# A change to a kernel

A Trainium2 kernel in raw Bass. Each change is traced through the code before it is run; then its result is given, and at the end why.

## The inputs

From the reference program:

~~~python
D_MODEL = 1024
BATCH = 1
SEQ = 512
DEPTH = 1
GRID_W = 64
CTX_LEN = 256
EPS = 1e-6
NA_HEADS = 8
HEAD_DIM = 64
NA_WIDTH = NA_HEADS * HEAD_DIM
NA_ROWS = 8
NA_COLS = 16
ROPE_THETA = 10000.0
SSD_HEADS = 8
SSD_HEAD_DIM = 64
SSD_WIDTH = SSD_HEADS * SSD_HEAD_DIM
SSD_GROUPS = 2
SSD_STATE = 128
SSD_CONV = 3
SSD_CHUNK = 128
GN = SSD_GROUPS * SSD_STATE
XBC_WIDTH = SSD_WIDTH + 2 * GN
MIX_WIDTH = NA_WIDTH + SSD_WIDTH
IN_WIDTH = 3 * NA_WIDTH + SSD_WIDTH + XBC_WIDTH + 2 * SSD_HEADS
D_FF = 2816
FFN_CONV = 3
DEPTH_2 = 2
N_META = 16
ATT_BLOCK = 128
ATT_HEADS = 16
ATT_HEAD_DIM = 64
DN_HEADS = 8
DN_HEAD_DIM = 128
DN_CONV = 4
DN_CHUNK = 64
FFN_DIM = 2816
N_ATTN_LAYERS = (DEPTH_2 + 1) // 2
N_DN_LAYERS = DEPTH_2 // 2
ATT_HD = ATT_HEADS * ATT_HEAD_DIM
DN_HD = DN_HEADS * DN_HEAD_DIM
ATT_IN = 4 * ATT_HD + ATT_HEADS
DN_IN = 4 * DN_HD + 2 * DN_HEADS
NEG = -1e30
_drawn_inputs = setup_inputs
def setup_inputs(seed=0):
    out = dict(first_inputs(seed))
    for name, value in second_inputs(seed + 1).items():
        if name != "x":
            out[name + "_2"] = value
    return out
def setup_inputs(seed=0):
    import zlib
    import numpy as np
    out = dict(_drawn_inputs(seed))
    spreads = {}
    factors = {'rpb': 3.511, 'ssd_conv_b': 7.49, 'ssd_d': 4.266, 'ffn_conv_b': 8.0}
    for name, (base, spread) in spreads.items():
        noise = np.random.default_rng([zlib.crc32(name.encode()), seed]).standard_normal(out[name].shape)
        drawn = base * np.exp(spread * noise) if base else spread * noise
        out[name] = __import__('jax').numpy.asarray(drawn.astype(out[name].dtype))
    for name, factor in factors.items():
        out[name] = (out[name] * factor).astype(out[name].dtype)
    return out
~~~

## The kernel

This version passes the check below. Parts that the changes do not touch are left out, as marked.

~~~python
from collections import deque, namedtuple
from contextlib import ExitStack
import numpy as np
import concourse.bass as bass
from concourse import mybir
F = mybir.dt.float32
R = mybir.dt.float32r
ALU = mybir.AluOpType
ACT = mybir.ActivationFunctionType
AX = mybir.AxisListType
D = 1024
KD = D // 128
S = 512
# ... lines 14 to 61 left out
    def at(self, sem, *event):
        return self.value[(sem, *event)]
    def up(self, sem, *event):
        self.sent[sem] += 1
        assert self.value[(sem, *event)] >= self.sent[sem], (sem, event)
        return self.handles[sem]
# ... lines 68 to 70 left out
    def up(self):
        self.n += 1
        return self.sem
# ... lines 74 to 76 left out
    def wait_ge(self, sem, value):
        if self.met.get(sem.name, 0) < value:
            self.eng.wait_ge(sem, value)
            self.met[sem.name] = value
# ... lines 81 to 89 left out
def program(nc, io):
    ctx = ExitStack()
    with ctx:
        handles = {n: ctx.enter_context(nc.semaphore(n)) for n in SEMS}
        sig = Signals(handles)
        at, up = sig.at, sig.up
# ... lines 96 to 100 left out
        ps = [ctx.enter_context(nc.psum_tensor(f"ps{i}", [128, 512], F)) for i in range(8)]
        MUL, ADD, SUB = ALU.mult, ALU.add, ALU.subtract
# ... lines 103 to 110 left out
        def put(kind, *ix, banks=0, of=4):
            plan.append((kind, *ix))
            if banks:
                banks_at[(kind, *ix)] = [next_bank(rings[of]) for _ in range(banks)]
            for name in SIGNALS.get(kind, "").split():
                sem, _, tag = name.partition("/")
                sig.mark(sem, kind, *ix, *([tag] if tag else []))
# ... lines 118 to 235 left out
        state = {"load": 0, "raw": 0, "cut": 0}
# ... lines 237 to 243 left out
        def cut_to(j, use):
            while state["cut"] <= j and state["raw"] < len(stream):
                kind, i = stream[state["raw"]]
# ... lines 247 to 259 left out
        def flush(before=1 << 30, now=1 << 30, spare=0):
# ... lines 261 to 512 left out
        ready_at = {}
        def sync_load(sp, w):
            def load(r):
                kind, i = stream[r]
# ... lines 517 to 535 left out
        def scalar_cut(ac, w):
            def cut(j):
# ... lines 538 to 541 left out
                elif slot_of[j] > 3:
                    w.wait_ge(s.lo_pool, at("lo_pool", "gated", 7))
# ... lines 544 to 546 left out
        def low_cut(eng, w, name):
            def cut(j):
# ... lines 549 to 552 left out
                eng.tensor_tensor(wl[slot_of[j]][:, 0:kc, :], raw[r % NRAW][:, 0:kc, :],
                                  wh[slot_of[j]][:, 0:kc, :].bitcast(F), SUB).then_inc(up(name, "cut", j), 1)
# ... lines 555 to 584 left out
        s1 = ExitStack()
# ... lines 586 to 696 left out
        def front_tensor(pe, w, held, free):
            def turn_x(i):
# ... lines 699 to 701 left out
                for h, b in enumerate(bank("turn_x", i)):
# ... lines 703 to 706 left out
                    ins.then_inc(up("turned", "turn_x", i, str(h)), 1)
# ... lines 708 to 735 left out
        def front_scalar(ac, w):
            def turn_x(i):
# ... lines 738 to 744 left out
                for h, b in enumerate(bank("turn_x", i)):
                    w.wait_ge(s.turned, at("turned", "turn_x", i, str(h)))
                    view = ps[b][:, 0:4 * n].rearrange("p (j n) -> p j n", j=4)
                    ac.activation(dst[:, 4 * h:4 * h + 4, t0:t0 + n], view,
                                  ACT.Copy).then_inc(up("copied", "turn_x", i, str(h)), 1)
# ... lines 750 to 768 left out
        def front_vector(dv, w, st):
# ... lines 770 to 795 left out
            def low1(c, x):
# ... lines 797 to 799 left out
                dv.scalar_tensor_tensor(out=hl[:, c, a:a + n], in0=sqb[i][:, 0:n], scalar=mod[:, c, g:g + 1],
                                        in1=hh[:, c, a:a + n].bitcast(F), op0=ADD,
                                        op1=SUB).then_inc(up("lo_dve", "low1", c, x), 1)
# ... lines 803 to 820 left out
        def front_gpsimd(po, w, st):
            def mod_(n):
# ... lines 823 to 830 left out
                po.tensor_tensor(x[:, 0:4, :], x[:, 0:4, :], x[:, 4:8, :], ADD).then_inc(st.up(), 1)
                w.wait_ge(st.sem, st.n)
                po.tensor_tensor(x[:, 0:2, :], x[:, 0:2, :], x[:, 2:4, :], ADD).then_inc(st.up(), 1)
# ... lines 834 to 858 left out
        otm = vflat[:, 0:2048].rearrange("p (m n) -> p m n", m=4)
# ... lines 860 to 940 left out
        def first_tensor(pe, w, held, free):
# ... lines 942 to 979 left out
            def na_turn(u):
                for e, b in enumerate(bank("na_turn", u)):
                    held(b)
                    w.wait_ge(s.exped, at("exped", "na_scores", u, str(e)))
# ... lines 984 to 986 left out
                    ins.then_inc(up("turned", "na_turn", u, str(e)), 1)
# ... lines 988 to 1006 left out
        def softplus_exp(ac, w, a, b, *of):
            w.wait_ge(s.sp_in, at("sp_in", *of, "0"))
            ac.activation(b, a, ACT.Exp).then_inc(up("sp_out", *of, "0"), 1)
# ... lines 1010 to 1016 left out
        def softplus_one(dv, w, a, b, exped, *of):
            w.wait_ge(s.sp_out, at("sp_out", *exped, "0"))
# ... lines 1019 to 1036 left out
        def first_scalar(ac, w):
# ... lines 1038 to 1087 left out
            def na_scores(u):
                for e in range(2):
                    i = 2 * u + e
                    x = sco[i % NSC]
                    w.wait_ge(s.maxed, at("maxed", "na_scores", u, str(e)))
                    ac.activation(x[:, :], x[:, :], ACT.Exp, bias=mx[:, i % 8:i % 8 + 1],
                                  accum_out=rs[:, i % 8:i % 8 + 1]).then_inc(up("exped", "na_scores", u, str(e)), 1)
            def na_turn(u):
                for e, b in enumerate(bank("na_turn", u)):
                    w.wait_ge(s.turned, at("turned", "na_turn", u, str(e)))
                    if u:
                        w.wait_ge(s.weighed, at("weighed", "na_values", u - 1))
                    ac.activation(pts[e], ps[b][:, :], ACT.Copy).then_inc(up("copied", "na_turn", u, str(e)), 1)
            def na_values(u):
# ... lines 1102 to 1104 left out
                ac.activation(otm[:, m, 128 * j:128 * j + 128], ps[b][:, 128:256],
# ... lines 1106 to 1110 left out
        def first_vector(dv, w, st):
# ... lines 1112 to 1140 left out
            def zero_pads():
                w.wait_ge(s.lo_dve, at("lo_dve", "low1", KD - 1, "c"))
# ... lines 1143 to 1154 left out
            def na_scores(u):
                w.wait_ge(s.scored, at("scored", "na_scores", u))
                w.wait_ge(s.biased, at("biased", "na_scores", u))
                for e, b in enumerate(bank("na_scores", u)):
                    i = 2 * u + e
                    x = sco[i % NSC]
                    if i >= NSC:
                        w.wait_ge(s.turned, at("turned", "na_turn", (i - NSC) // 2, str((i - NSC) % 2)))
# ... lines 1163 to 1166 left out
                    dv.tensor_reduce(mx[:, i % 8:i % 8 + 1], x[:, :], AX.X, ALU.max,
                                     negate=True).then_inc(up("maxed", "na_scores", u, str(e)), 1)
            def na_turn(u):
                w.wait_ge(s.exped, at("exped", "na_scores", u, "1"))
                dv.reciprocal(rs[:, 2 * u % 8:2 * u % 8 + 2], rs[:, 2 * u % 8:2 * u % 8 + 2]).then_inc(up("scaled", "na_turn", u), 1)
            def na_values(u):
                m, j = divmod(u, 4)
                b, = bank("na_values", u)
                o = otm[:, m, 128 * j:128 * j + 128]
                w.wait_ge(s.copied, at("copied", "na_values", u))
                dv.tensor_tensor(o, o, ps[b][:, 0:128], MUL).then_inc(up("scaled", "na_values", u), 1)
            return {"rope": rope, "dt_turn": dt_turn, "softplus": softplus_, "zero_pads": zero_pads, "conv": conv,
                    "na_scores": na_scores, "na_turn": na_turn, "na_values": na_values}
        def first_gpsimd(po, w, st):
            def na_scores(u):
# ... lines 1182 to 1185 left out
                for e in range(2):
                    if u >= 2:
                        w.wait_ge(s.maxed, at("maxed", "na_scores", u - 2, str(e)))
                    ins = po.tensor_tensor(bias[:, 2 * (u % 2) + e, :], rel[:, e, x0:x0 + 256], mask[:, j, :], ADD)
                ins.then_inc(up("biased", "na_scores", u), 1)
            return {"na_scores": na_scores}
        mh = ml = None
        sa.close()
        sa = ExitStack()
        mh = sbt(sa, "mh", [128, KD, S], R)
        ml = sbt(sa, "ml", [128, KD, S], R)
# ... lines 1197 to 1201 left out
        x1 = [qT[:, 2 * i:2 * i + 2, :] for i in range(2)]
# ... lines 1203 to 1209 left out
        Cs = [sbt(sb_, f"Cs{i}", [128, 512]) for i in range(4)]
# ... lines 1211 to 1213 left out
        s1.close()
# ... lines 1215 to 1221 left out
        fhl = sbt(sa, "fhl", [128, KD, S], R)
        fh = sbt(sa, "fh", [128, 8, S], R)
        fl = sbt(sa, "fl", [128, 8, S], R)
        gp = [sbt(sa, f"gp{i}", [128, S + 2]) for i in range(2)]
        gy = [sbt(sa, f"gy{i}", [128, S]) for i in range(2)]
# ... lines 1227 to 1236 stand in the diff
            "gp_zero": "pool_x", "fconv": "conved act_fn", "glu": "hi_set lo_dve",
        })
        def put_prep(u):
# ... lines 1240 to 1245 stand in the diff
            for k in ks:
# ... lines 1247 to 1258 stand in the diff
                            lambda m: [("scaled", "yout", 7, "b")], lambda m: "sq_dve",
                            [("biased", "na_scores", 15)])
        NORM_SSD = root_of(S, rstd[:, 0:S], ("sq_dve", "square", SQ_SSD, 3), 1.0 / 512, rstd[:, 0:S])
        for m in range(4):
            put_square(SQ_SSD, m)
        wo_j = first_of("wo")
# ... lines 1265 to 1272 left out
        def put_mixs_low(m):
            put("mixs_low", m)
            sig.mark("lo_pool" if m % 2 else "lo_dve", "mixs_low", m)
        for m in range(4):
            put("mixs", m)
            if m:
                put_mixs_low(m - 1)
# ... lines 1280 to 1286 stand in the diff
                          lambda m: "sq_dve" if m == KD - 1 else "sq_pool", [("normed", "mixs", 3)])
        NORM_1 = root_of(S, rstd[:, 0:S], ("sq_dve", "square", SQ_1, KD - 1), 1.0 / D, rstd[:, 0:S])
        down_j = first_of("down1", 2)
        SQ_2 = square_sum(S, rstd[:, 0:S], lambda m: xl[m], lambda m: [("took_d", "take", down_j + m)],
                          lambda m: "sq_dve" if m == KD - 1 else "sq_pool", [("normed", "norm2", KD - 1)])
# ... lines 1292 to 1297 left out
        gemm(("wo",), lambda j, m: put_square(SQ_1, m), tail=True, done=2)
# ... lines 1299 to 1305 left out
        put("gp_zero")
        def feed_up1(c):
            if c is not None and c < KD:
                put("norm2", c)
                take_sqb(("lo_dve", "low2", c), "norm2", c)
# ... lines 1311 to 1323 left out
        def by_rows(x):
            return x.rearrange("p (r w) -> p r w", w=64)
        def by_columns(x):
            return x.rearrange("p (w r) -> p r w", r=8)
# ... lines 1328 to 1333 left out
        def scan_tensor(pe, w, held, free):
            def rates1():
                b, b2 = bank("rates1")
# ... lines 1337 to 1339 left out
                w.wait_ge(s.scaled, at("scaled", "steps1"))
                pe.matmul(v[:, :, 0:8], C("upper"), dA[:, :, 0:8], start=True, stop=True)
                pe.matmul(v[:, :, 8:16], C("lower"), dA[:, :, 8:16], start=True,
                          stop=True).then_inc(up("multiplied", "rates1", "cum"), 1)
                pe.matmul(ps[b2][:, 0:96].rearrange("p (c h) -> p c h", h=16), C("ones"), dA[:, :, :], start=True,
                          stop=True).then_inc(up("multiplied", "rates1", "tot"), 1)
                free[b] = [(s.scaled, at("scaled", "rates1", "pos"))]
                free[b2] = [(s.exped, at("exped", "rates1", "cd"))]
            def turn_s(c):
                b, b2 = bank("turn_s", c)
# ... lines 1350 to 1353 left out
                ins.then_inc(up("turned", "turn_s", c, "0"), 1)
# ... lines 1355 to 1358 left out
                ins.then_inc(up("turned", "turn_s", c, "1"), 1)
                free[b] = [(s.copied, at("copied", "turn_s", c, "0"))]
                free[b2] = [(s.copied, at("copied", "turn_s", c, "1"))]
            def state_(k):
                d, c, _ = STATES[k]
                b, = bank("state", k)
                held(b)
                name = "pool_x" if d else "scaled"
                w.wait_ge(handles[name], at(name, "state", k))
                w.wait_ge(s.copied, at("copied", "turn_s", c, "1"))
# ... lines 1369 to 1371 left out
                ins.then_inc(up("multiplied", "state", k), 1)
                free[b] = [(s.h_run, at("h_run", "run", k))]
            def prep(u):
                c, g = divmod(u, 2)
                b, *bs = bank("prep", u)
                held(b)
                w.wait_ge(s.act_fn, at("act_fn", "silu_x", 1))
                pe.matmul(ps[b][:, 0:128], xbc[:, 4 + g, TOK[c]:TOK[c] + 128], xbc[:, 6 + g, TOK[c]:TOK[c] + 128],
                          start=True, stop=True).then_inc(up("multiplied", "prep", u, "cb"), 1)
                free[b] = [(s.scaled, at("scaled", "prep", u, "cb"))]
                for d, b in enumerate(bs):
                    held(b)
                    for e in range(4):
                        hd = 8 * d + 4 * g + e
# ... lines 1386 to 1398 stand in the diff
                    o = ps[b][64 * (e % 2):64 * (e % 2) + 64, 128 * (e // 2):128 * (e // 2) + 128]
                    hd = 4 * g + e
                    for d in range(2):
                        x = 2 * (u % 2) + d
                        pe.matmul(o, x1[c % 2][:, d, 64 * hd:64 * hd + 64], Ms[x][:, 128 * e:128 * e + 128],
                                  start=d == 0, stop=False)
                        ins = pe.matmul(o, Hst[:, d, c, 64 * hd:64 * hd + 64], Cs[x][:, 128 * e:128 * e + 128],
                                        start=False, stop=d == 1)
                ins.then_inc(up("weighed", "yout", u), 1)
                free[b] = [(s.scaled, at("scaled", "yout", u, "a1"))]
            return {"rates1": rates1, "turn_s": turn_s, "state": state_, "prep": prep, "yout": yout}
        def scan_scalar(ac, w):
            def mix(m):
                w.wait_ge(s.scaled, at("scaled", "na_values", 4 * m + 3))
                w.wait_ge(s.mm_done, at("mm_done", end_of("z") - 1))
                ac.activation(by_rows(mh[:, m, 0:S]), by_columns(otm[:, m, :]),
                              ACT.Copy).then_inc(up("hi_set", "mix", m), 1)
            def steps1():
                w.wait_ge(s.vec_in, 16)
                ac.activation(small[:, 16:32], col("a_log", 0, 16), ACT.Exp).then_inc(up("act_fn", "steps1"), 1)
            def rates1():
                v = ps[bank("rates1")[1]][:, 0:96].rearrange("p (c h) -> p c h", h=16)
                w.wait_ge(s.scaled, at("scaled", "rates1", "raw"))
                ac.activation(cdec[:, :, :], v, ACT.Exp).then_inc(up("exped", "rates1", "cd"), 1)
                ac.activation(wend[:, :, :], wend[:, :, :], ACT.Exp).then_inc(up("exped", "rates1", "we"), 1)
            def turn_s(c):
                b, b2 = bank("turn_s", c)
                w.wait_ge(s.turned, at("turned", "turn_s", c, "0"))
# ... lines 1427 to 1433 stand in the diff
                    for e in range(4):
# ... lines 1435 to 1446 stand in the diff
            def norm2(c):
                i, _ = sqb_at["norm2", c]
                w.wait_ge(s.normed, at("normed", "norm2", c))
                ac.activation(fhh[:, c, :], sqb[i][:, 0:S], ACT.Identity, bias=mod[:, SH2 + c, 0:1],
                              scale=1.0).then_inc(up("hi_set", "norm2", c), 1)
            def take_up1(j):
# ... lines 1453 to 1457 left out
                w.wait_ge(s.pool_x, at("pool_x", "gp_zero"))
# ... lines 1459 to 1463 left out
                ac.activation(gy[f % 2][:, :], gy[f % 2][:, :], ACT.Silu).then_inc(up("act_fn", "fconv", f), 1)
            def glu(f):
                g = next(i for i, (g0, gn) in enumerate(GROUPS) if f < g0 + gn)
                j = first_of("up1", g) + 2 * (f - GROUPS[g][0]) + 1
                w.wait_ge(s.took_d, at("took_d", "take", j))
# ... lines 1469 to 1481 stand in the diff
                dv.scalar_tensor_tensor(out=dA[:, :, :], in0=dts[:, :, :], scalar=-1.0,
                                        in1=small[:, 16:32].unsqueeze(1).broadcast_to([128, 6, 16]), op0=MUL,
                                        op1=MUL).then_inc(up("scaled", "steps1"), 1)
            def rates1():
                v = [ps[b][:, 0:96].rearrange("p (c h) -> p c h", h=16) for b in bank("rates1")]
                w.wait_ge(s.multiplied, at("multiplied", "rates1", "cum"))
                dv.tensor_scalar(ncum[:, :, :], v[0], -1.0, None, MUL).then_inc(up("scaled", "rates1", "neg"), 1)
                dv.tensor_copy(cumc[:, :, :], v[0]).then_inc(up("scaled", "rates1", "pos"), 1)
                w.wait_ge(s.multiplied, at("multiplied", "rates1", "tot"))
                w.wait_ge(s.scaled, at("scaled", "rates1", "neg"))
                dv.tensor_tensor(wend[:, :, :], v[1], ncum[:, :, :], ADD).then_inc(up("scaled", "rates1", "raw"), 1)
                w.wait_ge(s.exped, at("exped", "rates1", "we"))
                dv.tensor_tensor(wend[:, :, :], wend[:, :, :], dts[:, :, :],
                                 MUL).then_inc(up("scaled", "rates1", "we"), 1)
            def state_(k):
# ... lines 1497 to 1499 left out
                w.wait_ge(s.copied, at("copied", "turn_s", c, "0"))
                w.wait_ge(s.scaled, at("scaled", "rates1", "we"))
                if k >= 4:
                    w.wait_ge(s.multiplied, at("multiplied", "state", k - 4))
                dv.tensor_tensor(heads(xw[k % 4][:, :]), heads(xtm[:, c, :]), over(wend[:, c, 0:8], 64),
                                 MUL).then_inc(up("scaled", "state", k), 1)
            def run(k):
                d, c, first = STATES[k]
                b, = bank("state", k)
                if first:
                    w.wait_ge(s.multiplied, at("multiplied", "state", k))
                    dv.tensor_copy(Hrun[:, d, :], ps[b][:, :]).then_inc(up("h_run", "run", k), 1)
# ... lines 1512 to 1515 left out
                w.wait_ge(s.h_run, at("h_run", "run", k - 2))
                w.wait_ge(s.exped, at("exped", "rates1", "cd"))
                dv.tensor_tensor(heads(now), heads(was), over(cdec[:, c, 8 * d:8 * d + 8], 64), MUL).then_inc(st.up(), 1)
                w.wait_ge(st.sem, st.n)
                w.wait_ge(s.multiplied, at("multiplied", "state", k))
                dv.tensor_tensor(now, now, ps[b][:, :], ADD).then_inc(up("h_run", "run", k), 1)
            def prep(u):
                c, g = divmod(u, 2)
# ... lines 1524 to 1530 stand in the diff
                for d, b in enumerate(bs):
# ... lines 1532 to 1553 stand in the diff
                w.wait_ge(s.weighed, at("weighed", "yout", u))
                w.wait_ge(s.act_fn, at("act_fn", "silu_z"))
                if u:
                    w.wait_ge(s.scaled, at("scaled", "yout", u - 1, "b"))
                for j in range(2):
                    m = 2 * g + j
                    dv.scalar_tensor_tensor(out=yt[:, j, :], in0=xbc[:, m, TOK[c]:TOK[c] + 128], scalar=col("ssd_d", m),
                                            in1=ps[b][:, 128 * j:128 * j + 128], op0=MUL,
                                            op1=ADD).then_inc(up("scaled", "yout", u, f"a{j}"), 1)
                dst = zs[:, 2 * g:2 * g + 2, 128 * c:128 * c + 128]
                w.wait_ge(s.scaled, at("scaled", "yout", u, "a1"))
                dv.tensor_tensor(dst, dst, yt[:, :, :], MUL).then_inc(up("scaled", "yout", u, "b"), 1)
            def mixs(m):
                w.wait_ge(s.rstd_a, at("rstd_a", "spread", NORM_SSD))
                w.wait_ge(s.scaled, at("scaled", "yout", 7, "b"))
                w.wait_ge(s.squared, at("squared", "square", SQ_SSD, 3))
                dv.scalar_tensor_tensor(out=zs[:, m, :], in0=zs[:, m, :], scalar=col("ssd_norm_w", m),
                                        in1=rstd[:, 0:S], op0=MUL, op1=MUL).then_inc(up("normed", "mixs", m), 1)
            def mixs_low(m):
                if m % 2 == 0:
                    w.wait_ge(s.hi_set, at("hi_set", "mixs", m))
                    w.wait_ge(s.normed, at("normed", "mixs", m))
                    dv.tensor_tensor(ml[:, 4 + m, :], zs[:, m, :], mh[:, 4 + m, :].bitcast(F),
                                     SUB).then_inc(up("lo_dve", "mixs_low", m), 1)
            def take_gated(j):
                p = panels[j]
                n = p.m if p.stage == "wo" else 24 + p.m
# ... lines 1581 to 1600 left out
            def low2(c):
# ... lines 1602 to 1604 left out
                dv.scalar_tensor_tensor(out=fhl[:, c, :], in0=sqb[i][:, 0:S], scalar=mod[:, SH2 + c, 0:1],
                                        in1=fhh[:, c, :].bitcast(F), op0=ADD,
                                        op1=SUB).then_inc(up("lo_dve", "low2", c), 1)
            def fconv(f):
# ... lines 1609 to 1612 left out
                if f >= 2:
                    w.wait_ge(s.hi_set, at("hi_set", "glu", f - 2))
                    w.wait_ge(s.lo_dve, at("lo_dve", "glu", f - 2))
# ... lines 1616 to 1629 left out
                dv.tensor_tensor(gy[f % 2][:, :], gy[f % 2][:, :], evac(j)[0][0],
                                 MUL).then_inc(up("took_d", "take", j), 1)
            def glu(f):
                g = next(i for i, (g0, gn) in enumerate(GROUPS) if f < g0 + gn)
                k = f - GROUPS[g][0]
                w.wait_ge(s.hi_set, at("hi_set", "glu", f))
# ... lines 1636 to 1642 stand in the diff
            def x1_(c):
                i = c % 2
                w.wait_ge(s.copied, at("copied", "turn_s", c, "0"))
                if c >= 2:
                    w.wait_ge(s.weighed, at("weighed", "yout", 2 * (c - 2) + 1))
                for d in range(2):
                    ins = po.tensor_tensor(heads(x1[i][:, d, :]), heads(xtm[:, c, :]),
                                           over(dts[:, c, 8 * d:8 * d + 8], 64), MUL)
                ins.then_inc(up("pool_x", "x1", c), 1)
            def state_(k):
                d, c, _ = STATES[k]
                if not d:
                    return
                w.wait_ge(s.copied, at("copied", "turn_s", c, "0"))
                w.wait_ge(s.scaled, at("scaled", "rates1", "we"))
                if k >= 4:
# ... lines 1659 to 1672 stand in the diff
                    po.tensor_tensor(ml[:, 4 + m, :], zs[:, m, :], mh[:, 4 + m, :].bitcast(F),
                                     SUB).then_inc(up("lo_pool", "mixs_low", m), 1)
            def gp_zero():
# ... lines 1676 to 1682 stand in the diff
        s1 = ExitStack()
        acc0 = sbt(s1, "acc0", [128, KD, L])
        hh0 = sbt(s1, "hh0", [128, KD, L], R)
        hl0 = sbt(s1, "hl0", [128, KD, L], R)
        sa = ExitStack()
# ... lines 1688 to 1723 left out
        s1.close()
        s1 = ExitStack()
        with ExitStack() as st:
            spent = [sbt(st, f"dspent{i}", [128, 8, L], R) for i in range(2)][1]
        dk = sbt(s1, "dk", [128, 8, L])
        dv_ = sbt(s1, "dv", [128, 8, L])
# ... lines 1730 to 1755 left out
        fhh1 = sbt(s1, "fhh1", [128, KD, L], R)
        fhl1 = sbt(s1, "fhl1", [128, KD, L], R)
        for got, to in zip(ffn_and_slots(1), (ffn, wide_at)):
            to.append(got)
        outb = [sbt(s1, f"outb{i}", [128, D]) for i in range(4)]
        s1.close()
# ... lines 1762 to 1789 left out
        def x_done(q, c):
            return ("pool_x" if on_pool(q, c) else "step_x", "x", q, c)
        def put_x(q, c):
# ... lines 1793 to 1795 left out
            sig.mark("pool_x" if on_pool(q, c) else "step_x", "x", q, c)
# ... lines 1797 to 1838 left out
        SIGNALS.update({
            "high": "hi_set", "low": "lo_dve", "rowsq": "squared", "rows": "summed", "ffn_zero": "pool_x",
            "uconv0": "copied conved act_fn", "uconv1": "copied conved normed hi_set lo_pool",
        })
        def conv_ffn(n, a, q):
# ... lines 1844 to 1861 left out
            ready_at[up_] = lambda p, k: [("lo_dve", "low", a, k)]
            ready_at[down] = lambda p, k: [("lo_pool", "uconv1", n, GROUPS[p.group][0] + k)]
        KEYS = tiles_of(L)
        P_AT = [0, 528, 928, 1200, 1344]
        ASPLIT = [(0, 0, 16), (1, 0, 144), (2, 0, 272), (3, 0, 400), (4, 0, 400), (4, 400, 128)]
        BSPLIT = [(0, 0, 264), (0, 264, 264), (1, 128, 400), (2, 256, 272), (3, 384, 144), (4, 512, 16)]
        SIGNALS.update({
            "log_gates": "turned scaled sp_in/0 sp_out/0", "gates_log": "sp_in/1 sp_out/1", "gates_end": "sp_done",
            "cumulated": "turned copied/0 copied/1 scaled", "split_c": "turned hi_set copied lo_dve",
# ... lines 1871 to 2100 left out
        for c0 in range(0, KD, 4):
# ... lines 2102 to 2104 left out
        def second_sync(sp, w):
# ... lines 2106 to 2108 left out
            def turn_out(c0, i):
                o = outb[i][:, 128 * c0:128 * c0 + 512]
                w.wait_ge(handles[out_by(c0, i)], at(out_by(c0, i), "turn_out", c0, i))
                sp.dma_start(io["out"][0, 128 * i:128 * i + 128, 128 * c0:128 * c0 + 512], o).then_inc(s.out_d, 16)
            return {"lev_load": lev_load, "turn_out": turn_out}
        def last16_tensor(pe, w, held, free, kind, x, j, event):
# ... lines 2115 to 2121 left out
            ins.then_inc(up("turned", kind), 1)
# ... lines 2123 to 2125 left out
        def forget_tensor(pe, w, held, free):
# ... lines 2127 to 2165 left out
            def row_max(p, i):
# ... lines 2167 to 2171 left out
                w.wait_ge(s.lo_dve, at("lo_dve", "split_c"))
# ... lines 2173 to 2218 left out
            def mixing(p, half):
# ... lines 2220 to 2223 left out
                w.wait_ge(s.exped, at("exped", "weights", p, 5 if half else 3))
# ... lines 2225 to 2247 left out
        def forget_scalar(ac, w):
# ... lines 2249 to 2305 left out
            def weights(p, i):
                k, q0, wide = BSPLIT[i]
                t0, tn = KEYS[k]
                c0 = P_AT[k] + q0 - t0
# ... lines 2310 to 2316 left out
                ins.then_inc(up("exped", "weights", p, i), 1)
# ... lines 2318 to 2338 left out
        def scaled_by_rstd(dv, w, j, a, part_=slice(0, 128)):
# ... lines 2340 to 2343 left out
        def forget_vector(dv, w, st):
# ... lines 2345 to 2366 left out
                dv.tensor_tensor_scan(cT[:, :], one, cT[:, :], 0.0, MUL, ADD).then_inc(up("scaled", "cumulated"), 1)
            def att_consts():
# ... lines 2369 to 2374 left out
                dv.tensor_copy(sel[:, :], inv[:, 0:16]).then_inc(up("lo_dve", "att_consts"), 1)
            def split_c():
# ... lines 2377 to 2379 left out
                dv.tensor_tensor(c2[96:112, :], cT[:, :], c2[0:16, :].bitcast(F),
                                 SUB).then_inc(up("lo_dve", "split_c"), 1)
# ... lines 2382 to 2388 left out
            def take_sig(j):
                p = panels[j].group
                if p >= 2:
                    w.wait_ge(s.hi_set, at("hi_set", "gated", p - 2))
                    w.wait_ge(s.lo_pool, at("lo_pool", "gated", p - 2))
                scaled_by_rstd(dv, w, j, aog[p % 2])
            def pair_norm(p, m):
# ... lines 2396 to 2399 left out
                w.wait_ge(s.lo_dve, at("lo_dve", "att_consts"))
# ... lines 2401 to 2453 left out
        def forget_gpsimd(po, w, st):
            def gated(pr):
                w.wait_ge(s.hi_set, at("hi_set", "gated", pr))
                po.tensor_tensor(ol0[:, pr, :], aog[pr % 2][:, :], oh0[:, pr, :].bitcast(F),
                                 SUB).then_inc(up("lo_pool", "gated", pr), 1)
            return {"gated": gated}
        def stream_scalar(ac, w):
# ... lines 2461 to 2482 left out
            def uconv(n, f, par):
                kind = f"uconv{par}"
# ... lines 2485 to 2489 left out
                if f >= 2 and par == 0:
                    w.wait_ge(s.lo_pool, at("lo_pool", "uconv1", n, f - 2))
# ... lines 2492 to 2494 left out
                ac.activation(y[:, t], fp[par][:, t], ACT.Copy,
                              scale=col(f"f{n}c0", f + NF * par)).then_inc(up("copied", kind, n, f), 1)
                if par == 0:
                    w.wait_ge(s.conved, at("conved", kind, n, f))
                    ac.activation(y[:, t], y[:, t], ACT.Gelu_apprx_tanh).then_inc(up("act_fn", kind, n, f), 1)
                    return
                w.wait_ge(s.normed, at("normed", kind, n, f))
                if g:
                    w.wait_ge(s.mm_done, at("mm_done", end_of(f"down{n + 2}", g - 1) - 1))
                ac.activation(ffn[n][0][0][:, k, t], fy[2 * (f % 2)][:, t],
                              ACT.Copy).then_inc(up("hi_set", kind, n, f), 1)
# ... lines 2506 to 2509 left out
            def turn_out(c0, i):
                if out_by(c0, i) == "copied":
                    w.wait_ge(s.turned, at("turned", "turn_out", c0, i))
                    ac.activation(outb[i][:, 128 * c0:128 * c0 + 512], ps[bank("turn_out", c0, i)[0]][:, :],
                                  ACT.Copy).then_inc(up("copied", "turn_out", c0, i), 1)
# ... lines 2515 to 2517 left out
        def stream_tensor(pe, w, held, free):
# ... lines 2519 to 2529 left out
            def turn_out(c0, i):
# ... lines 2531 to 2538 left out
                ins.then_inc(up("turned", "turn_out", c0, i), 1)
                free[b] = [(handles[out_by(c0, i)], at(out_by(c0, i), "turn_out", c0, i))]
            return {"rows": rows, "turn_out": turn_out}
        def stream_vector(dv, w, st):
# ... lines 2543 to 2558 left out
            def low_(a, c):
# ... lines 2560 to 2563 left out
                dv.scalar_tensor_tensor(out=low[:, c, :], in0=xa[c], scalar=col(name, c), in1=high[:, c, :].bitcast(F),
                                        op0=MUL, op1=SUB).then_inc(up("lo_dve", "low", a, c), 1)
            def take_up(j):
# ... lines 2567 to 2569 left out
                if n == 0:
                    w.wait_ge(s.pool_x, at("pool_x", "ffn_zero", n))
# ... lines 2572 to 2576 left out
            def uconv(n, f, par):
                kind = f"uconv{par}"
                _, fp, fy = ffn[n]
                y, u, t0 = fy[2 * (f % 2) + par][:, SEEN[n]], fp[par], SEEN[n].start
                w.wait_ge(s.copied, at("copied", kind, n, f))
# ... lines 2582 to 2584 left out
                dv.scalar_tensor_tensor(out=y, in0=u[:, 2 + t0:2 + L], scalar=col(f"f{n}c2", f + NF * par), in1=y,
                                        op0=MUL, op1=ADD).then_inc(up("conved", kind, n, f), 1)
                if par:
                    g = fy[2 * (f % 2)][:, SEEN[n]]
                    w.wait_ge(s.conved, at("conved", kind, n, f))
                    w.wait_ge(s.act_fn, at("act_fn", "uconv0", n, f))
                    dv.tensor_tensor(g, g, y, MUL).then_inc(up("normed", kind, n, f), 1)
# ... lines 2592 to 2595 left out
            def turn_out(c0, i):
                if out_by(c0, i) == "scaled":
                    w.wait_ge(s.turned, at("turned", "turn_out", c0, i))
                    dv.tensor_copy(outb[i][:, 128 * c0:128 * c0 + 512],
                                   ps[bank("turn_out", c0, i)[0]][:, :]).then_inc(up("scaled", "turn_out", c0, i), 1)
# ... lines 2601 to 3058 left out
                dv.tensor_tensor(low, r, high.bitcast(F), SUB).then_inc(up("lo_dve", "froot", G), 1)
# ... lines 3060 to 3156 left out
                dv.tensor_tensor(y, y, ogT[:, m, :], MUL).then_inc(up("scaled", "fmul", G, e), 1)
                w.wait_ge(s.hi_set, at("hi_set", "fmul", G, e))
                dv.tensor_tensor(ol1[:, m, :], y, oh1[:, m, :].bitcast(F), SUB).then_inc(up("lo_dve", "fmul", G, e), 1)
# ... lines 3160 to 3174 left out
                po.tensor_tensor(u.qv, u.qv, u.ex(), MUL).then_inc(up("pool_x", "ub", G, n), 1)
# ... lines 3176 to 3182 left out
                po.tensor_tensor(y, y, ogT[:, m, :], MUL).then_inc(up("pool_x", "fmul", G, e), 1)
# ... lines 3184 to 3336 left out
~~~

## The check

Each version is built for the chip and then run in the instruction-level simulator with its race detector on. The run must end, and the outputs must be finite and agree with the reference within bounds. A version can fail by a data race, a semaphore race, a deadlock, NaN or inf, wrong values, a read of memory that it has not written, or a refusal by the build. The simulator fills memory that was never written with NaN and refuses most reads of bytes that still belong to an earlier tile. The race detector takes semaphore waits and drains, with what follows from them, as order. Queue order serves between TensorE's matmuls and transposes, except in the row-tile case below; on another engine it does not order a compute instruction's write after an earlier compute instruction's read, whatever the distance. It also counts as data races, when nothing orders them, two engines on one PSUM bank and 32-partition quadrant, reads included; two matmuls from different row tiles of one tiling mode into one bank and quadrant; and two Pool instructions in which different Q7 cores both read or both write the same 16 partitions, the cores being counted from each operand's start partition. A wait on an engine's compute instruction covers its earlier compute instructions. Most reads of SBUF or PSUM bytes last written under another tensor's name are refused, padding included.

## Change 1, to the kernel above

~~~diff
--- before.py
+++ after.py
@@ -1227,10 +1227,10 @@
         sa.close()
         operand["wo"], operand["up1"], operand["down1"] = (mh, ml), (fhh, fhl), (fh, fl)
         SIGNALS.update({
-            "mix": "hi_set lo_dve",
+            "mix": "hi_set lo_pool",
             "turn_s": "turned/0 turned/1 copied/0 copied/1",
-            "prep": "multiplied/cb multiplied/0 multiplied/1 scaled/cb scaled/0 scaled/1 exped/s0 exped/s1 exped/c0 exped/c1"
-                    " scaled/m0 scaled/m1 pool_x/c0 pool_x/c1",
+            "prep": "multiplied/cb multiplied/0 multiplied/1 scaled/cb scaled/0 scaled/1",
+            "decay_s": "exped/0 exped/1", "decay_c": "exped/0 exped/1 pool_x/0 pool_x/1", "masked": "scaled/0 scaled/1",
             "x1": "pool_x", "state": "multiplied", "run": "h_run",
             "yout": "weighed scaled/a0 scaled/a1 scaled/b",
             "mixs": "normed hi_set", "gain2": "scaled", "norm2": "normed hi_set", "low2": "lo_dve",
@@ -1240,6 +1240,8 @@
             if u % 2 == 0:
                 put("x1", u // 2)
             put("prep", u, banks=3, of=8)
+            for kind in ("decay_s", "decay_c") if u < 6 else ("decay_c", "decay_s"):
+                put(kind, u)
         for turned, ks in (((4, 5), (0, 1)), ((0,), (2, 3)), ((3,), (4, 5)), ((1, 2), (6, 7, 8, 9))):
             for c in turned:
                 put("turn_s", c, banks=2, of=8)
@@ -1247,12 +1249,15 @@
                 sig.mark("pool_x" if k % 2 else "scaled", "state", k)
                 put("state", k, banks=1, of=8)
                 put("run", k)
-        put_prep(0)
-        put_prep(1)
+        for u in range(2):
+            put_prep(u)
+            put("masked", u)
         for u in range(8):
             if u < 6:
                 put_prep(u + 2)
             put("yout", u, banks=1, of=8)
+            if u < 6:
+                put("masked", u + 2)
             if u % 2 == 0:
                 put("mix", u // 2)
         SQ_SSD = square_sum(S, rstd[:, 0:S], lambda m: zs[:, m, :],
@@ -1280,7 +1285,7 @@
         put_mixs_low(3)
         def mixs_low(m):
             return ("lo_pool" if m % 2 else "lo_dve", "mixs_low", m)
-        ready_at["wo"] = lambda p, k: [("hi_set", "mix", 3), ("lo_dve", "mix", 3)] if k < 4 else [mixs_low(k - 4)]
+        ready_at["wo"] = lambda p, k: [("hi_set", "mix", 3), ("lo_pool", "mix", 3)] if k < 4 else [mixs_low(k - 4)]
         ready_at["up1"] = lambda p, k: [("lo_dve", "low2", k)]
         ready_at["down1"] = lambda p, k: [("lo_dve", "glu", GROUPS[p.group][0] + k)]
         SQ_1 = square_sum(S, rstd[:, 0:S], lambda m: xl[m], lambda m: [("took_d", "take", wo_j + m)],
@@ -1386,13 +1391,13 @@
                         ins = pe.matmul(ps[b][:, 128 * e:128 * e + 128], dA[:, c, hd:hd + 1].to_broadcast([128, 128]),
                                         C(TRI[d]), start=True, stop=True)
                     ins.then_inc(up("multiplied", "prep", u, str(d)), 1)
-                    free[b] = [(s.exped, at("exped", "prep", u, f"c{d}"))]
+                    free[b] = [(s.exped, at("exped", "decay_c", u, str(d)))]
             def yout(u):
                 c, g = divmod(u, 2)
                 b, = bank("yout", u)
                 held(b)
-                w.wait_ge(s.pool_x, at("pool_x", "prep", u, "c1"))
-                w.wait_ge(s.scaled, at("scaled", "prep", u, "m1"))
+                w.wait_ge(s.pool_x, at("pool_x", "decay_c", u, "1"))
+                w.wait_ge(s.scaled, at("scaled", "masked", u, "1"))
                 for d in range(2):
                     w.wait_ge(s.h_run, at("h_run", "run", 2 * ORDERS[d].index(c) - 2 + d))
                 for e in range(4):
@@ -1427,7 +1432,7 @@
                 ac.activation(xtm[:, c, :], ps[b][:, :], ACT.Copy).then_inc(up("copied", "turn_s", c, "0"), 1)
                 w.wait_ge(s.turned, at("turned", "turn_s", c, "1"))
                 ac.activation(Btm[:, c, :], ps[b2][:, 0:256], ACT.Copy).then_inc(up("copied", "turn_s", c, "1"), 1)
-            def prep(u):
+            def decay_s(u):
                 c, g = divmod(u, 2)
                 for d in range(2):
                     w.wait_ge(s.scaled, at("scaled", "prep", u, str(d)))
@@ -1435,12 +1440,14 @@
                         hd = 8 * d + 4 * g + e
                         ins = ac.activation(seg[d][:, 128 * e:128 * e + 128], seg[d][:, 128 * e:128 * e + 128], ACT.Exp,
                                             bias=ncum[:, c, hd:hd + 1])
-                    ins.then_inc(up("exped", "prep", u, f"s{d}"), 1)
+                    ins.then_inc(up("exped", "decay_s", u, str(d)), 1)
+            def decay_c(u):
                 for d, b in enumerate(bank("prep", u)[1:]):
                     x = 2 * (u % 2) + d
+                    w.wait_ge(s.multiplied, at("multiplied", "prep", u, str(d)))
                     if u >= 2:
                         w.wait_ge(s.weighed, at("weighed", "yout", u - 2))
-                    ac.activation(Cs[x][:, :], ps[b][:, :], ACT.Exp).then_inc(up("exped", "prep", u, f"c{d}"), 1)
+                    ac.activation(Cs[x][:, :], ps[b][:, :], ACT.Exp).then_inc(up("exped", "decay_c", u, str(d)), 1)
             def mixs(m):
                 w.wait_ge(s.normed, at("normed", "mixs", m))
                 ac.activation(mh[:, 4 + m, :], zs[:, m, :], ACT.Copy).then_inc(up("hi_set", "mixs", m), 1)
@@ -1469,13 +1476,10 @@
                 if g:
                     w.wait_ge(s.mm_done, at("mm_done", end_of("down1", g - 1) - 1))
                 ac.activation(fh[:, f - GROUPS[g][0], :], gy[f % 2][:, :], ACT.Copy).then_inc(up("hi_set", "glu", f), 1)
-            return {"mix": mix, "steps1": steps1, "rates1": rates1, "turn_s": turn_s, "prep": prep, "mixs": mixs,
+            return {"mix": mix, "steps1": steps1, "rates1": rates1, "turn_s": turn_s, "decay_s": decay_s,
+                    "decay_c": decay_c, "mixs": mixs,
                     "norm2": norm2, "fconv": fconv, "glu": glu}, {"up1": take_up1}
         def scan_vector(dv, w, st):
-            def mix(m):
-                w.wait_ge(s.hi_set, at("hi_set", "mix", m))
-                dv.tensor_tensor(by_rows(ml[:, m, 0:S]), by_columns(otm[:, m, :]), by_rows(mh[:, m, 0:S]).bitcast(F),
-                                 SUB).then_inc(up("lo_dve", "mix", m), 1)
             def steps1():
                 w.wait_ge(s.act_fn, at("act_fn", "steps1"))
                 w.wait_ge(s.sp_done, at("sp_done", "softplus", 0))
@@ -1524,7 +1528,7 @@
                 b, *bs = bank("prep", u)
                 w.wait_ge(s.multiplied, at("multiplied", "prep", u, "cb"))
                 if u >= 2:
-                    w.wait_ge(s.scaled, at("scaled", "prep", u - 2, "m1"))
+                    w.wait_ge(s.scaled, at("scaled", "masked", u - 2, "1"))
                 dv.tensor_tensor(CBm[u % 2][:, :, :], ps[b][:, 0:128].unsqueeze(1).broadcast_to([128, 2, 128]),
                                  C("upper", 128, 256).rearrange("p (d n) -> p d n", d=2),
                                  MUL).then_inc(up("scaled", "prep", u, "cb"), 1)
@@ -1532,22 +1536,23 @@
                     w.wait_ge(s.multiplied, at("multiplied", "prep", u, str(d)))
                     w.wait_ge(s.scaled, at("scaled", "rates1", "pos"))
                     if u:
-                        w.wait_ge(s.scaled, at("scaled", "prep", u - 1, f"m{d}"))
+                        w.wait_ge(s.scaled, at("scaled", "masked", u - 1, str(d)))
                     a = 8 * d + 4 * g
                     dv.tensor_tensor(four(seg[d][:, :]), four(ps[b][:, :]),
                                      cumc[:, c, a:a + 4].unsqueeze(2).broadcast_to([128, 4, 128]),
                                      ALU.min).then_inc(up("scaled", "prep", u, str(d)), 1)
+            def masked(u):
                 w.wait_ge(s.scaled, at("scaled", "prep", u, "cb"))
                 for d in range(2):
                     x = 2 * (u % 2) + d
-                    w.wait_ge(s.exped, at("exped", "prep", u, f"s{d}"))
+                    w.wait_ge(s.exped, at("exped", "decay_s", u, str(d)))
                     if u >= 2:
                         w.wait_ge(s.weighed, at("weighed", "yout", u - 2))
                     if u < 2:
                         w.wait_ge(s.multiplied, at("multiplied", "state", 9))
                     dv.tensor_tensor(four(Ms[x][:, :]), four(seg[d][:, :]),
                                      CBm[u % 2][:, d, :].unsqueeze(1).broadcast_to([128, 4, 128]),
-                                     MUL).then_inc(up("scaled", "prep", u, f"m{d}"), 1)
+                                     MUL).then_inc(up("scaled", "masked", u, str(d)), 1)
             def yout(u):
                 c, g = divmod(u, 2)
                 b, = bank("yout", u)
@@ -1636,7 +1641,7 @@
                 w.wait_ge(s.took_d, at("took_d", "take", first_of("up1", g) + 2 * k + 1))
                 dv.tensor_tensor(fl[:, k, :], gy[f % 2][:, :], fh[:, k, :].bitcast(F),
                                  SUB).then_inc(up("lo_dve", "glu", f), 1)
-            return {"mix": mix, "steps1": steps1, "rates1": rates1, "state": state_, "run": run, "prep": prep, "yout": yout,
+            return {"steps1": steps1, "rates1": rates1, "state": state_, "run": run, "prep": prep, "masked": masked, "yout": yout,
                     "mixs": mixs, "mixs_low": mixs_low, "gain2": gain2, "norm2": norm2, "low2": low2, "fconv": fconv, "glu": glu}, {
                 "wo": take_gated, "down1": take_gated, "up1": take_up1}
         def scan_gpsimd(po, w, st):
@@ -1659,14 +1664,18 @@
                     w.wait_ge(s.multiplied, at("multiplied", "state", k - 4))
                 po.tensor_tensor(heads(xw[k % 4][:, :]), heads(xtm[:, c, :]), over(wend[:, c, 8:16], 64),
                                  MUL).then_inc(up("pool_x", "state", k), 1)
-            def prep(u):
+            def mix(m):
+                w.wait_ge(s.hi_set, at("hi_set", "mix", m))
+                po.tensor_tensor(by_rows(ml[:, m, 0:S]), by_columns(otm[:, m, :]), by_rows(mh[:, m, 0:S]).bitcast(F),
+                                 SUB).then_inc(up("lo_pool", "mix", m), 1)
+            def decay_c(u):
                 c, g = divmod(u, 2)
                 for d in range(2):
                     x = 2 * (u % 2) + d
-                    w.wait_ge(s.exped, at("exped", "prep", u, f"c{d}"))
+                    w.wait_ge(s.exped, at("exped", "decay_c", u, str(d)))
                     po.tensor_tensor(four(Cs[x][:, :]), four(Cs[x][:, :]),
                                      xbc[:, 6 + g, TOK[c]:TOK[c] + 128].unsqueeze(1).broadcast_to([128, 4, 128]),
-                                     MUL).then_inc(up("pool_x", "prep", u, f"c{d}"), 1)
+                                     MUL).then_inc(up("pool_x", "decay_c", u, str(d)), 1)
             def mixs_low(m):
                 if m % 2:
                     w.wait_ge(s.hi_set, at("hi_set", "mixs", m))
@@ -1676,7 +1685,7 @@
                 w.wait_ge(s.scaled, at("scaled", "gain2"))
                 po.memset(gp[0][:, :], 0.0)
                 po.memset(gp[1][:, :], 0.0).then_inc(up("pool_x", "gp_zero"), 1)
-            return {"x1": x1_, "state": state_, "prep": prep, "mixs_low": mixs_low, "gp_zero": gp_zero}
+            return {"mix": mix, "x1": x1_, "state": state_, "decay_c": decay_c, "mixs_low": mixs_low, "gp_zero": gp_zero}
         xa = [xT[:, c, :] for c in range(KD)]
         s2 = ExitStack()
         ssum = sbt(s2, "ssum", [128, L])
~~~

### Trace

1. The hunks in order.
- `SIGNALS`: "mix" swaps `lo_dve` for `lo_pool`; "prep" is split into `prep`, `decay_s`, `decay_c` and `masked`, on semaphores `multiplied`, `scaled`, `exped` and `pool_x`.
- `put_prep`: after `prep`, puts `decay_s`, `decay_c` for u < 6, and the reverse for u = 6, 7.
- Plan loop: `masked` for 0 and 1 follows each prep; `masked(u+2)` follows `yout(u)`.
- `ready_at["wo"]`: waits `lo_pool` for mix 3.
- PE `prep`: `free[b]` names `decay_c`; PE `yout` waits on the new names.
- ACT: `prep` splits into `decay_s` (`seg`) and `decay_c` (`Cs`, from PSUM), with a new wait on `multiplied`.
- DVE: `mix` is removed; `prep` stops at `seg`; `masked` writes `Ms`.
- Pool: `mix` is added (`ml`, `otm`, `mh`); `prep` is renamed `decay_c`. The return dictionaries follow.

2. Event order on the semaphores. `up` asserts that an event's value is at least the count sent, so the marking order must fit the issue order. On `exped` (ACT) the plan for u = 0 gives s0, s1, c0, c1, and ACT issues the same. For u = 6 the plan gives c0, c1, s0, s1, and ACT follows that plan. On `scaled` (DVE), u = 0 gives cb, 0, 1, then `masked` 0, 1. For `yout(0)` the DVE marks a0, a1, b, and then `masked(2)` 0, 1. These counts fit.

3. Is `seg` overwritten too early? There are two `seg` buffers, one per d, for all u. DVE `prep(2)` waits `at("scaled", "masked", 1, d)`, and `masked(1)` stands before it in the plan. In iteration 0 the order is prep(2), yout(0), masked(2); iteration 1 begins with prep(3), which waits for masked(2). At the end, prep(7) is in iteration 5 and masked(6) in iteration 4. Each `masked` read of `seg[d]` is thus done before the next write. `CBm[u % 2]` is guarded by `masked(u - 2, "1")`, which covers the earlier `masked` instruction as well. `seg` reuse closes.

4. Can the waits form a cycle? DVE `masked(2)` waits for `exped decay_s(2)` and `weighed yout(0)`. PE `yout(0)` waits for `decay_c(0)` on Pool and `masked(0)`, both planned earlier. For u = 6, ACT `decay_c(6)` waits for `weighed yout(4)`, which needs `masked(4)` (iteration 2), Pool `decay_c(4)` and run events. None needs an ACT instruction after `decay_c(6)`. DVE `yout(4)` needs `weighed yout(4)`, and `masked(6)` then needs `decay_s(6)`, which comes after `decay_c(6)`. The chain runs forward, with no cycle.

5. Pool `mix(m)`. It waits `hi_set mix m`; ACT `mix` first waits for `na_values` `scaled` and for `mm_done` of z, so `otm` and `mh` are written before Pool reads them. All operands are SBUF, which GpSimd may access, over all 128 partitions, so each core keeps its own partitions. `ml[:, m]` for m < 4 and `ml[:, 4 + m]` for `mixs_low` are disjoint. PE reads through `ready_at["wo"]`, which names `lo_pool mix 3`, and that covers mixes 0 to 2 as earlier instructions of Pool. The mark on `lo_pool` precedes the odd `mixs_low`. The earlier owner of `ml`'s bytes is in left-out lines; ACT's same waits precede this write. Nothing printed speaks against the move.

6. The PSUM banks of prep, for u < 6. `bank("prep", u)[1:]` holds the cumulative product for d = 0, 1. DVE `prep` reads it: `four(ps[b][:, :])` in the `ALU.min` instruction, after `multiplied prep u d`. ACT `decay_c` reads the same bank, `ac.activation(Cs[x][:, :], ps[b][:, :], ACT.Exp)`. For u = 0 ACT has first executed `decay_s(0)`, which contains `w.wait_ge(s.scaled, at("scaled", "prep", u, str(d)))` for d = 0 and 1. Both DVE reads are therefore complete before ACT's reads. Middle trip u = 3 is the same. `exped decay_c` then also implies that DVE has finished with the bank, so `free[b]` suffices.

7. The same banks for u = 6. The plan puts `decay_c` first, so ACT reaches it without the `scaled prep 6` waits. The waits in `decay_c(6)` are `multiplied prep 6 d` and `weighed yout(4)`. DVE's read of the bank also starts on `multiplied prep 6 d`, after `masked(5)`. Question: does `weighed yout(4)` carry DVE's read of bank d? PE `yout(4)` waits for `pool_x decay_c(4,1)`, `scaled masked(4,1)`, `h_run`, and `held` on its own bank. `masked(4)` is issued on DVE in iteration 2, while DVE `prep(6)` is issued in iteration 4, so the wait covers nothing of `prep(6)`. The iteration allocates four banks from a ring of eight, so under plain rotation the `yout(4)` bank was last `yout(2)`'s, whose free event is `scaled yout 2 a1`, also earlier than `prep(6)`.

8. Does an earlier ACT wait cover it? The last ACT wait on `scaled` from these pieces is `decay_s(5)`, for `scaled prep 5 1`. The `mix` waits name `na_values`, older still. The printed plan loop puts no weight cut for ACT between `decay_s(5)` and `decay_c(6)`. On the printed lines, nothing orders DVE's `ALU.min` read of `ps[b]` for u = 6 against ACT's `Exp` read of the same bank in all four quadrants.

9. Is a pair of reads a fault? The Trainium skill's PSUM page reports that two different engines on one bank and quadrant collide even for a ScalarE read with a VectorE read, and that colliding reads return wrong data. The check counts reads as well. The pair at u = 6, d = 0 therefore meets the definition, and u = 7 repeats it with `weighed yout(5)`.

10. A consequence: for u = 6, 7 `free[b]` is `exped decay_c`, which no longer implies that DVE's read is over, so a later matmul into that bank could also run beside it. That is the same missing order, met later.

11. Weighing. Semaphore numbering, the `seg`, `CBm` and `Ms` reuse, the Pool `mix` and the absence of a cycle all hold. The swapped order at u = 6 drops the only wait that separated DVE's and ACT's reads of a bank. The missing order is present on every schedule; the forecast is a PSUM bank conflict reported as a data race at `decay_c(6)`.

Verdict before the run: it fails with a data race (chance of passing: 5 in 100).

### Result

The version failed with a data race.

~~~text
PsumBankConflict: PSUM bank conflict (core 0): Activation READ(ps3) and the earlier DVE READ(ps3) both use PSUM bank 3, partitions 0-31, and nothing orders them: the earlier instruction is DVE instruction #382 and engine Activation is only synchronized with DVE instructions through #375.
Prior Instruction I-23028 : DVE TensorTensor wait:S[scaled]>=87 out=[dt.float32@t_seg0_set:[[512, 128], [1, 512]]] in=[dt.float32@ps3_set:[[512, 128], [1, 512]], dt.float32@t_cumc_set+48:[[96, 128], [1, 4], [0, 128]]] op=AluOpType.min  update:S[scaled]++1
Current Instruction I-19777 : ACT Activation wait:S[weighed]>=21 out=[dt.float32@t_Cs0_set:[[512, 128], [1, 512]]] in=[dt.float32@ps3_set:[[512, 128], [1, 512]], 0, 1, 0] func=ActivationFunctionType.Exp  update:S[exped]++1
~~~

## Trying a fix

Steps 7 to 9 found it. `ps3`, `t_seg0` and DVE #382 are `prep(6)`, d = 0; Activation's `t_Cs0` with `weighed` >= 21 (16 `na_values` plus `yout` 0 to 4) is `decay_c(6)`. #375, seven DVE instructions earlier, is `prep 5 1`, the wait of `decay_s(5)`.

~~~diff
--- before.py
+++ after.py
@@ -1444,4 +1444,5 @@
             def decay_c(u):
                 for d, b in enumerate(bank("prep", u)[1:]):
+                    w.wait_ge(s.scaled, at("scaled", "prep", u, str(d)))
                     x = 2 * (u % 2) + d
                     w.wait_ge(s.multiplied, at("multiplied", "prep", u, str(d)))
~~~

Each `Exp` out of the bank now follows DVE's `min`, for u = 6 and 7 alike, and `exped decay_c` again frees the bank for TensorE. The swapped order stays. DVE `prep(6)` needs only `masked(5)` and TensorE, neither behind `decay_c(6)`, so no cycle arises; u = 7 is alike. Event counts do not move. The remaining risk is a later fault that this one hid, likeliest around the Pool `mix` and left-out owners of `otm` or `ml`. Chance of passing: 89 in 100.

The patched version passed the check.

The run confirms that the order in `decay_c` clears the conflict for u = 6 and 7; the patched version was not run on a chip. The wait cures the fault. `Exp` can no longer start before DVE's `min`, and the `multiplied` wait is now implied. DVE `prep(6)` also names waits for `masked(4)` and `rates1 pos`; both are earlier on DVE, and `masked(5)` covers them. Naming #375 rests on the printed order, with no left-out DVE instruction between.

## Why change 1 failed

The deciding rule stands in the check and in the message: two engines on one bank and quadrant with nothing that orders them, reads included. In the passing kernel, one ACT `prep` ran the `seg` exponentials, with their `scaled` waits, before the `Cs` ones. By the Trainium skill's PSUM page, the reads can return wrong data on a chip when the two overlap. This version on a chip: not run.

The trace in hindsight. Step 7 decided it: `weighed yout(4)` "covers nothing of `prep(6)`". Step 8 rightly named `decay_s(5)` as ACT's last wait on `scaled` before `decay_c(6)`.

Step 10 is false in "a later matmul into that bank could also run beside it". Under step 7's own rotation (`next_bank` is left out), the next matmul into the d = 0 bank of `prep(6)` is `yout(7)`'s. PE waits there for `at("scaled", "masked", u, "1")`, which covers DVE's `prep(6)` read. Later PE work follows that wait too. Step 6's "cumulative product" is a slip in naming: the matmul of `dA` with `C(TRI[d])` leaves sums in the bank, and the exponential is taken only afterwards; nothing in the argument rests on it.

Step 5 left the earlier owner of `ml` to left-out lines. The patched version keeps the Pool `mix` and passed, which settles that for the simulator.

To carry over. When one engine's step is split and the halves are reordered, list which half carried each wait on another engine. Then check every PSUM bank both engines touch, read against read included.
